# A change to a kernel

A Trainium2 kernel in raw Bass. Each change is traced through the code before it is run; then its result is given, and at the end why.

## The inputs

From the reference program:

~~~python
D_MODEL = 1024
BATCH = 1
SEQ = 256
DEPTH = 2
GRID_W = 64
CTX_LEN = 256
N_MIXERS = 2
HEAD_SIZE = 64
N_HEADS = D_MODEL // HEAD_SIZE
DECAY_LORA = 64
ICLR_LORA = 64
VRES_LORA = 32
GATE_LORA = 128
GN_EPS = 64e-5
N_DIR = 2
CHUNK = 128
SG_GROUPS = 16
SG_FFN = 4 * D_MODEL
SG_HALF = SG_FFN // 2
N_EXPERTS = 16
N_EXPERT_GROUPS = 4
TOP_K = 2
EXPERT_FFN = 512
N_MOD = 6
NORM_EPS = 1e-6
LN_EPS = 1e-5
kernel_name = "hybrid_rwkv7_chunksgu_groupmoe_prefix"
~~~

The reference program's inputs, by name, type and shape:

~~~text
x: float32 [1, 256, 1024]
c: float32 [1, 1024]
ctx: float32 [1, 256, 1024]
c_ctx: float32 [1024]
w_mod: float32 [2, 1024, 6144]
b_mod: float32 [2, 6144]
norm1_g: float32 [2, 1024]
norm2_g: float32 [2, 1024]
rw_mu: float32 [1, 6, 1024]
rw_wr: float32 [1, 1024, 1024]
rw_wk: float32 [1, 1024, 1024]
rw_wv: float32 [1, 1024, 1024]
rw_wo: float32 [1, 1024, 1024]
rw_w0: float32 [1, 2, 1024]
rw_w1: float32 [1, 2, 1024, 64]
rw_w2: float32 [1, 2, 64, 1024]
rw_a0: float32 [1, 2, 1024]
rw_a1: float32 [1, 2, 1024, 64]
rw_a2: float32 [1, 2, 64, 1024]
rw_v0: float32 [0, 1024]
rw_v1: float32 [0, 1024, 32]
rw_v2: float32 [0, 32, 1024]
rw_g1: float32 [1, 1024, 128]
rw_g2: float32 [1, 128, 1024]
rw_kk: float32 [1, 1024]
rw_ka: float32 [1, 1024]
rw_rk: float32 [1, 16, 64]
rw_lnx_g: float32 [1, 1024]
rw_lnx_b: float32 [1, 1024]
sg_w_in: float32 [1, 1024, 4096]
sg_b_in: float32 [1, 4096]
sg_ln_g: float32 [1, 2048]
sg_ln_b: float32 [1, 2048]
sg_w_s: float32 [1, 16, 128, 128]
sg_b_s: float32 [1, 16, 128]
sg_w_out: float32 [1, 2048, 1024]
w_router: float32 [1024, 16]
router_bias: float32 [16]
ex_w_gate: float32 [2, 16, 1024, 512]
ex_w_up: float32 [2, 16, 1024, 512]
ex_w_down: float32 [2, 16, 512, 1024]
final_g: float32 [1024]
~~~

## The kernel

This version passes the check below. Parts that the changes do not touch are left out, as marked.

~~~python
import concourse.bass as bass
from concourse import mybir
from contextlib import ExitStack
from math import exp
F32 = mybir.dt.float32
ACT = mybir.ActivationFunctionType
ALU = mybir.AluOpType
AX = mybir.AxisListType
P = 128
D = 1024
KT = D // P
T = 256
NT = T // P
HEADS, HS = 16, 64
GRID_W = 64
EXPERTS, FFN = 16, 512
# ... lines 17 to 22 left out
UNIT = 4096
RING = 6
DECAY = exp(-0.5)
LEVELS = [2, 4, 8, 16, 32, 64]
def bc(ap, dim, shape):
    return ap.unsqueeze(dim).broadcast_to(shape)
def build(nc, A, out):
    ctx = ExitStack()
    with ctx:
        def sem(name):
            return ctx.enter_context(nc.semaphore(name))
        ARENA = 53184
        arena = ctx.enter_context(nc.sbuf_tensor("arena", [P, ARENA], F32))
        psum = ctx.enter_context(nc.psum_tensor("psum", [P, 8 * 512], F32))
        def bank(i):
            return psum[:, 512 * i:512 * i + 512]
# ... lines 39 to 54 left out
        ident = keep(P)
        ones = keep(P)
        xT = keep(KT, T)
        cols = keep(3, P)
        modc = keep(2, 48, 2)
        silc = keep(KT, 32)
        modsel = keep(2)
        gs = keep(5, KT)
        epsc = keep(4)
        tie = keep(16)
        before = keep(P)
        iota = keep(P)
        wr = keep(KT, EXPERTS)
        rbias = keep(EXPERTS)
        route = keep(512)
# ... lines 70 to 77 left out
        fin_cols, bu_cols = cols[:, 0, 104:112], cols[:, 0, 112:128]
# ... lines 79 to 90 left out
        V = rw(4, D)
# ... lines 92 to 99 left out
        bonus = rw(NT, HEADS)
        Yacc = rw(NT, D)
        TEMP_AT = rw.at
        wo = [arena[:, KEEP_END + UNIT * s:KEEP_END + UNIT * (s + 1)] for s in range(2)]
        kk_tmp = [tanw, loa]
        lora1 = arena[:, TEMP_AT - NT * D:TEMP_AT + 1024].rearrange("p (w k c) -> p w k c", w=3, c=P)
        pj = Place(TEMP_AT + 1024)
        hT = pj(KT, 2 * T)
        xx = pj(KT, 2 * T)
        xj = [pj(KT, 2 * T), pj(KT, 2 * T)]
        slots2 = [pj(UNIT), pj(UNIT)]
        xtok = arena[:, pj.at - 4 * UNIT:pj.at - 3 * UNIT].rearrange("p (t d) -> p t d", d=D)
        xcT = xx[:, 0:4, :].rearrange("p a b -> p (a b)").rearrange("p (k t) -> p k t", t=T)
        sq0 = xx[:, 4:8, :].rearrange("p a b -> p (a b)").rearrange("p (k t) -> p k t", t=T)
        crow = arena[0:16, pj.at - UNIT + 384:pj.at - UNIT + 512]
        prow = arena[:, pj.at - UNIT:pj.at - UNIT + 3 * P].rearrange("p (a b) -> p a b", b=P)
        modrow0 = arena[:, pj.at - UNIT + 512:pj.at - UNIT + 512 + 1024].rearrange("p (a b) -> p a b", b=512)
        rs0 = [arena[:, pj.at - 3 * UNIT + T * i:pj.at - 3 * UNIT + T * i + T] for i in range(2)]
        ck = Place(TEMP_AT)
        AT, BT, KTl, RT = ck(KT, P), ck(KT, P), ck(KT, P), ck(KT, P)
        Btok, Ktok = ck(D), ck(D)
        buf1, buf2 = ck(HEADS, P), ck(HEADS, P)
        X, XT, T1 = ck(HEADS, P), ck(HEADS, P), ck(HEADS, P)
        sig, icl, D0, D1, E2 = ck(KT, P), ck(KT, P), ck(KT, P), ck(KT, P), ck(KT, P)
# ... lines 124 to 131 stand in the diff
        rs = mx(T)
        gm = Place(mx.at)
        h2tok = mx(NT, D)
# ... lines 135 to 152 left out
        cst = sem("constants_made")
        rows_in, x_in, small_in, lora1_in, lora2_in = map(sem, ("rows_in", "x_in", "small_in", "lora1_in", "lora2_in"))
        rows_T, cols_ready, sil_ready = sem("rows_transposed"), sem("cols_ready"), sem("silu_ready")
        x_T, xT_ready = sem("x_transposed"), sem("xT_ready")
# ... lines 157 to 163 stand in the diff
        kk_raw, kk_sq, kk_ss, kk_mx, kk_rt, kk_ready = map(sem, ("kk_raw", "kk_squares", "kk_sums", "kk_max", "kk_root", "kk_ready"))
        z_mm, z_sig, lmid_r, d0_r, e_r = map(sem, ("z_done", "z_sigmoid", "mid_ready", "log_excl", "exps_ready"))
        til_r, prod_r, bon_mm, bon_ev = map(sem, ("tilde_ready", "bonus_prod", "bonus_done", "bonus_added"))
        bk_T, bk_tok = sem("tok_transposed"), sem("tok_ready")
        pr_mm, pr_ev = sem("pairs_done"), sem("pairs_masked")
        w1_mm, w1_ev = sem("w1_done"), sem("w1_ready")
        y1_mm, y1_ev = sem("y1_done"), sem("y1_added")
        xt2_r, tp_mm, tp_ev = sem("xt2_ready"), sem("x_transpose"), sem("xt_ready")
        t1_mm, t1_ev, x_mm, x_ev = map(sem, ("merge_nx", "merge_nx_masked", "merge_xnx", "merge_x_ready"))
# ... lines 173 to 183 stand in the diff
                 self.hidden, self.hidden_turned, self.hidden_ready, self.down, self.out, self.scattered) = (
                    sem(f"{name}_{x}") for x in (
                        "picked", "pick_turned", "gates_turned", "gathered", "staged", "gate_done", "up_done", "silu_done",
                        "hidden_done", "hidden_turned", "hidden_ready", "down_done", "out_ready", "scattered"))
        moe_s = [Pass(f"moe{l}") for l in range(2)]
        more_in = [sem(f"moe{l}_more_weights") for l in range(2)]
        gm_in = sem("gmlp_rows_in")
        u_pj, u_gl, v_pj, v_add, v_gl, v_ln0, v_sd, v_ln, ws_tr, ws_ev, sp_mm, sp_ev, go_mm = map(sem, (
# ... lines 192 to 200 left out
        STEPS = [(d, c) for d in range(2) for c in ((0, 1, 2, 3) if d == 0 else (1, 0, 3, 2))]
# ... lines 202 to 212 left out
        def _(sp):
# ... lines 214 to 216 left out
            for i, name in enumerate(("c", "c_ctx")):
                src = A[name].rearrange("a b -> (a b)") if len(A[name].shape) == 2 else A[name]
                sp.dma_start(crow[8 * i:8 * i + 8, :], src.rearrange("(r p) -> r p", p=P)).then_inc(c_in, 16)
            for u in range(12):
                if u == RING:
                    for i, name in enumerate(("ctx", "x")):
                        sp.dma_start(xtok[:, 2 * i:2 * i + 2, :], A[name][0].rearrange("(t p) d -> p t d", p=P)).then_inc(x_in, 16)
                if u >= RING:
                    sp.wait_ge(mod_done, u - RING + 1)
                unit(U_MOD0 + u, A["w_mod"][0].rearrange("(k p) (u f) -> u p k f", p=P, f=512)[u])
            for n, (w, h) in enumerate([(w, h) for w in ("rw_wk", "rw_wv", "rw_wr") for h in range(2)]):
                if n == 1:
                    sp.wait_ge(mod_cols, 12)
                if n >= 2:
                    sp.wait_ge(pj_mm, 4 * (n - 1))
                sp.dma_start(slots2[n % 2].rearrange("p (k f) -> p k f", f=512),
                             A[w][0].rearrange("(k p) (h f) -> h p k f", p=P, f=512)[h]).then_inc(pslot[n % 2], 16)
# ... lines 234 to 245 left out
            sp.wait_ge(til_r, 8)
# ... lines 247 to 253 stand in the diff
                src = [A["ex_w_gate"][l].rearrange("(i e) (k p) f -> i e p k f", p=P, e=2),
                       A["ex_w_up"][l].rearrange("(i e) (k p) f -> i e p k f", p=P, e=2),
                       A["ex_w_down"][l].rearrange("(i e) (k p) f -> i e p k f", p=P, e=2)]
                used = (moe_s[l].gate, moe_s[l].up, moe_s[l].down)
# ... lines 258 to 264 stand in the diff
                            sp.wait_ge(*freed[n - RING])
# ... lines 266 to 290 left out
            for u in range(4):
                freed[U_WIN + u] = (u_pj, 4 * (u + 1))
# ... lines 293 to 299 stand in the diff
                    sp.wait_ge(freed[U_MOD1 + u - RING], n_more + PAIRS)
# ... lines 301 to 374 left out
        def _(act):
# ... lines 376 to 391 left out
            def mod_rows(l, us):
                rows = (modrow0, modrow1)[l]
                for u in us:
                    act.wait_ge(mod_done, 12 * l + u + 1)
                    if u >= 2:
                        act.wait_ge(mod_cols, 12 * l + u - 1)
                    act.copy(rows[:, u % 2, :], bank(5 + u % 2)).then_inc(mod_row, 1)
# ... lines 399 to 403 left out
            mod_rows(0, range(2, 8))
            for b in range(8):
# ... lines 406 to 419 stand in the diff
            for q in range(27):
                act.wait_ge(pj_mm, q + 1)
                src = bank(q % 7)
                if q == 24:
                    act.wait_ge(kk_ready, 1)
                if q < 8:
                    ins = act.copy(kT[:, q, :], src)
                elif q < 16:
                    hf, t = (q - 8) // 4, (q - 8) % 4
                    ins = act.copy(V[:, t, 512 * hf:512 * hf + 512], src)
                elif q < 24:
                    ins = act.copy(rT[:, q - 16, :], src[:, 0:T])
                elif q == 24:
                    ins = act.activation(tanw, src, ACT.Tanh)
                elif q == 25:
                    ins = act.copy(loa, src)
# ... lines 436 to 443 stand in the diff
                act.activation(icl[:, m, :], bank(5 + 2 * (m // 4))[:, P * (m % 4):P * (m % 4) + P], ACT.Sigmoid,
                               bias=a0_cols[d][:, m:m + 1]).then_inc(z_sig, 1)
            def decays(n, m):
# ... lines 447 to 450 left out
                act.activation(sig[:, m, :], bank(1 + 2 * (m // 4))[:, P * (m % 4):P * (m % 4) + P], ACT.Sigmoid,
                               bias=w0_cols[d][:, m:m + 1]).then_inc(z_sig, 1)
            def scales(n):
                act.wait_ge(lmid_r, 2 * n + 2)
                if n:
                    act.wait_ge(s_mid, n)
                act.activation(smid, lmid, ACT.Exp, scale=-DECAY).then_inc(e_r, 1)
                act.activation(send[n % 2], lend, ACT.Exp, scale=-DECAY).then_inc(e_r, 1)
                act.wait_ge(d0_r, n + 1)
                act.activation(E2, D1, ACT.Exp, scale=DECAY).then_inc(e_r, 1)
# ... lines 461 to 466 stand in the diff
                decays(0, m)
            scales(0)
            for n, (d, c) in enumerate(STEPS):
                more, last = n + 1 < len(STEPS), n % 4 == 3
# ... lines 471 to 479 left out
                for i in range(6):
                    for g in range(4):
                        act.wait_ge(tp_mm, 24 * n + 4 * i + g + 1)
                        dst = X if i == 0 else XT
                        act.copy(dst[:, 4 * g:4 * g + 4, :], bank(2 * g).rearrange("p (a b) -> p a b", b=P)).then_inc(tp_ev, 1)
# ... lines 485 to 499 stand in the diff
                for b in range(4):
                    act.wait_ge(ht_mm, 4 * l + b + 1)
                    act.copy(h2tok[:, b // 2, 512 * (b % 2):512 * (b % 2) + 512], bank(4 + b)).then_inc(ht_r, 1)
# ... lines 503 to 509 left out
            def moe(l):
# ... lines 511 to 517 left out
                with act.Fori(0, MORE) as i:
                    with act.If(n_more > i):
# ... lines 520 to 532 stand in the diff
                               bias=bu_cols[:, m:m + 1]).then_inc(u_gl, 1)
# ... lines 534 to 537 left out
            for b in range(4):
                act.wait_ge(ws_tr, b + 1)
# ... lines 540 to 551 stand in the diff
        @block.vector
        def _(dve):
            steps = [0]
            def link(ins):
                steps[0] += 1
                ins.then_inc(dst, 1)
                dve.wait_ge(dst, steps[0])
            def send_step(ins):
                steps[0] += 1
                ins.then_inc(dst, 1)
            def mods(l):
                dve.wait_ge(mod_cols, 12 * (l + 1))
                dve.wait_ge(cols_ready, 3)
                link(dve.tensor_tensor(modc[:, l, :, :], bank(7)[:, 0:96].rearrange("p (a b) -> p a b", b=2),
                                       bc(bm_cols[l], 2, [P, 48, 2]), ALU.add))
                m = modc[:, l, :, :]
                todo = [(0, m[:, 8:16, 1], n1_cols[0]), (1, m[:, 8:16, 0], n1_cols[0]), (2, m[:, 32:40, 0], n2_cols[0])] if l == 0 \
# ... lines 569 to 602 stand in the diff
                send_step(dve.tensor_tensor(xx[:, a:b, to], H[:, a:b, fr], H[:, a:b, to], ALU.subtract))
                send_step(dve.tensor_scalar(xx[:, a:b, edge], H[:, a:b, edge], -1.0, None, ALU.mult))
# ... lines 605 to 625 left out
                def squares(m):
                    dve.tensor_tensor(kk_tmp[m % 2], kkT[:, m, :], kkT[:, m, :], ALU.mult).then_inc(kk_sq, 1)
# ... lines 628 to 644 left out
            for i, j in enumerate((2, 3, 0, 1, 4, 5)):
                if i == 3:
                    kk_norms()
                if i >= 2:
                    dve.wait_ge(pj_mm, read_by[i - 2])
                lo = T if j in (0, 5) else 0
                for k in range(KT):
# ... lines 652 to 657 stand in the diff
                if part == 0:
                    dve.wait_ge(z_sig, 16 * n + 16)
                    rev = slice(None, None, -1) if d else slice(None)
# ... lines 661 to 695 left out
            for n, (d, c) in enumerate(STEPS):
# ... lines 697 to 733 left out
                for l in range(5):
                    for g in range(4):
                        hd = slice(4 * g, 4 * g + 4)
                        dve.wait_ge(t1_mm, 24 * n + 4 * l + g + 1)
                        dve.tensor_tensor(T1[:, hd, :], bank(2 * g).rearrange("p (a t) -> p a t", t=P),
                                          bc(merge_mask[:, 7 * d + 1 + l, :], 1, [P, 4, P]), ALU.mult).then_inc(t1_ev, 1)
                    for g in range(4):
                        hd = slice(4 * g, 4 * g + 4)
                        dve.wait_ge(x_mm, 24 * n + 4 * l + g + 1)
                        if l == 0:
                            dve.wait_ge(tp_ev, 24 * n + g + 1)
# ... lines 745 to 750 stand in the diff
                    dve.wait_ge(t1_mm, 24 * n + 20 + g + 1)
                    dve.tensor_copy(T1[post, hd, pre], bank(2 * g)[post, :].rearrange("p (a t) -> p a t", t=P)[:, :, pre]).then_inc(t1_ev, 1)
                for g in range(4):
                    hd = slice(4 * g, 4 * g + 4)
                    dve.wait_ge(x_mm, 24 * n + 20 + g + 1)
                    dve.wait_ge(tp_ev, 24 * n + 20 + g + 1)
                    dve.tensor_tensor(XT[pre, hd, post], XT[pre, hd, post],
# ... lines 758 to 763 stand in the diff
                    dve.wait_ge(s_mid, n + 1)
                    link(dve.tensor_tensor(tmp, psum[:, 3072:4096].rearrange("p (k t) -> p k t", t=P),
                                           bc(hones, 1, [P, KT, P]), ALU.mult))
                    link(dve.tensor_tensor(tmp, tmp, S, ALU.add))
                    dve.tensor_tensor(S, tmp, bc(send[n % 2], 2, [P, KT, P]), ALU.mult).then_inc(s_ev, 1)
                    dve.wait_ge(s_ev, ns + 1)
                if lat:
# ... lines 771 to 814 stand in the diff
                dve.wait_ge(cst, CONSTS[0])
                R = route
                M, wts = R[:, 384:416], R[:, 416:448]
# ... lines 818 to 847 left out
                dve.tensor_tensor(sel_e, sel_e, bc(R[:, 96:104], 2, [P, 8, 4]), ALU.mult).then_inc(m_r, 1)
                dve.wait_ge(m_r, l + 1)
                w3, rk = wts.rearrange("p (t e) -> p t e", e=16), R[:, 448:480]
                link(dve.tensor_tensor(wts, M, R[:, 0:32], ALU.mult))
                link(dve.tensor_reduce(R[:, 104:106], w3, AX.X, ALU.add))
# ... lines 853 to 862 stand in the diff
                link(dve.tensor_tensor_scan(cum, ones[:, 0:16], extra, 0.0, ALU.mult, ALU.add))
                four, lots = R[:, 208:212], R[:, 212:220]
                link(dve.tensor_tensor(four, cum[:, 15:16].broadcast_to([P, MORE]), iota[:, 0:2 * MORE:2], ALU.is_gt))
# ... lines 866 to 921 left out
                dve.tensor_copy(ye, psum[:, 3072:4096]).then_inc(Q.out, 1)
# ... lines 923 to 928 stand in the diff
                with dve.Fori(0, MORE) as i:
                    with dve.If(n_more > i):
                        choose_further(Q, i)
                        pair(Q, i + PAIRS)
# ... lines 933 to 946 stand in the diff
                dve.wait_ge(v_pj, q + 1)
# ... lines 948 to 961 left out
            for g in range(VG):
# ... lines 963 to 975 stand in the diff
                for i in range(k):
                    mm = pe.matmul(dest, lhs(i), rhs(i), start=(i == 0), stop=(i == k - 1))
                return mm
# ... lines 979 to 988 left out
            def mod_turn(l, u):
                pe.wait_ge(mod_row, 12 * l + u + 1)
                for m in range(4):
                    j = 4 * u + m
                    mm = pe.matmul(bank(7)[:, 2 * j:2 * j + 2], (modrow0, modrow1)[l][:, u % 2, P * m:P * m + P], modsel,
# ... lines 994 to 999 stand in the diff
            pe.wait_ge(dst, 1)
            for u in range(12):
# ... lines 1002 to 1004 left out
                if u == 1:
                    pe.wait_ge(rows_in, 16 * 13)
# ... lines 1007 to 1012 stand in the diff
                    for b in range(8):
                        if b >= 4:
                            pe.wait_ge(xT_ready, b - 3)
                        for a in range(2):
                            for t in range(2):
                                k = 2 * (b % 4) + a
# ... lines 1019 to 1038 stand in the diff
            def kk_sum(m):
# ... lines 1040 to 1043 left out
            q = 0
# ... lines 1045 to 1055 stand in the diff
                w = slot(2 + hf)
                for t in range(4):
                    pe.wait_ge(pj_ev, q - 6)
                    product(bank(q % 7), lambda k: xj[1][:, k, P * t:P * t + P], lambda k: w[:, k, :], KT).then_inc(pj_mm, 1)
# ... lines 1060 to 1093 left out
            for n, (d, c) in enumerate(STEPS):
# ... lines 1095 to 1109 left out
                def by_head(at, m, left, right, with_state, done):
                    if with_state is not None:
                        pe.matmul(psum[:, at + P * m:at + P * m + P], with_state[:, m, :], S[:, m, :], start=True, stop=False,
                                  skip_group_check=True)
                    for h in (2 * m, 2 * m + 1):
                        mm = pe.matmul(psum[:, at + 64 * h:at + 64 * h + 64], left[:, place(h), :], right[:, 64 * h:64 * h + 64],
                                       start=with_state is None, stop=True, skip_group_check=with_state is not None)
                    if m % 4 == 3:
                        mm.then_inc(done, 1)
# ... lines 1119 to 1214 left out
                if lat:
                    pe.wait_ge(u_ev, 2 * n + 2)
                    for m in range(8):
                        by_head(2048, m, buf2, U, None, y_mm)
            pe.wait_ge(y_ev, 4)
            pe.wait_ge(s_ev, 6)
            for m in range(8):
# ... lines 1222 to 1235 stand in the diff
                w = wo[m // 4].rearrange("p (k f) -> p k f", f=512)
# ... lines 1237 to 1246 stand in the diff
                        mm = pe.transpose(bank(4 + b)[:, P * a:P * a + P],
                                          h2T[:, 4 * (b % 2) + a, P * (b // 2):P * (b // 2) + P], ident)
                    mm.then_inc(ht_mm, 1)
                pe.wait_ge(m_r, l + 1)
                M = [route[:, 384 + 16 * t:400 + 16 * t] for t in range(2)]
                R = bank(3)
# ... lines 1253 to 1333 left out
            norm(2, sq)
            router(0, 2)
# ... lines 1336 to 1344 stand in the diff
                w = ring[n % RING].rearrange("p (k f) -> p k f", f=512)
                product(bank(m // 2)[:, T * (m % 2):T * (m % 2) + T], lambda k: w[:, k, P * (m % 4):P * (m % 4) + P],
                        lambda k: h2T[:, k, :], KT).then_inc(u_pj, 1)
# ... lines 1348 to 1372 left out
            for u in range(4):
# ... lines 1374 to 1377 left out
                for m in range(KT):
                    for k in range(4):
                        mm = pe.matmul(bank(m // 2)[:, T * (m % 2):T * (m % 2) + T], w[:, k, P * m:P * m + P],
# ... lines 1381 to 1393 stand in the diff
                        k = 4 * j + a
# ... lines 1395 to 1414 left out
~~~

## The check

Each version is built for the chip and then run in the instruction-level simulator with its race detector on. The run must end, and the outputs must be finite and agree with the reference within bounds. A version can fail by a data race, a semaphore race, a deadlock, NaN or inf, wrong values, a read of memory that it has not written, or a refusal by the build. The simulator fills memory that was never written with NaN and refuses most reads of bytes that still belong to an earlier tile.

## Change 1, to the kernel above

~~~diff
--- before.py
+++ after.py
@@ -124,8 +124,10 @@
         W, U, S = ck(D), ck(D), ck(KT, P)
         yo = Place(TEMP_AT)
         lng, lnb = yo(D), yo(D)
-        ysq, gT, ygT = yo(NT, D), yo(KT, T), yo(KT, T)
+        ysq = yo(NT, D)
         ym, yv, yr = yo(NT * HEADS), yo(NT * HEADS), yo(NT * HEADS)
+        gT, ygT = yo(KT, T), yo(KT, T)
+        yb = [E2.rearrange("p k t -> p (k t)"), D0.rearrange("p k t -> p (k t)")]
         mx = Place(RING_AT + RING * UNIT)
         h2T = mx(KT, T)
         sq = mx(KT, T)
@@ -157,7 +159,8 @@
         loaded = [sem(f"unit_loaded{s}") for s in range(RING)]
         mod_done, mod_row, mod_cols = sem("mod_unit_done"), sem("mod_row_ready"), sem("mod_cols_done")
         c_in, c_T, silc0 = sem("c_in"), sem("c_transposed"), sem("silu_zeros")
-        n_sq, n_ss, n_rt, n_h = sem("norm_squares"), sem("norm_sum"), sem("norm_root"), sem("norm_ready")
+        n_sq, n_ss, n_rt, n_m, n_h = map(sem, ("norm_squares", "norm_sum", "norm_root", "norm_scaled", "norm_ready"))
+        mods_r, x_tile = sem("mods_ready"), sem("x_tile_updated")
         dst = sem("dve_step")
         xj_ready, pj_mm, pj_ev = sem("mix_ready"), sem("proj_done"), sem("proj_evacuated")
         pslot = [sem("proj_loaded0"), sem("proj_loaded1")]
@@ -173,11 +176,11 @@
         u_mm, u_ev, y_mm, y_ev, s_mm, s_ev, s_mid = map(sem, (
             "u_done", "u_ready", "y_done", "y_added", "state_done", "state_next", "state_mid"))
         wo_in, ln_in = sem("wo_in"), sem("lnx_in")
-        g_mm, g_ev, var_r, sd_r, y_r, y_T, yg_r, o_mm, x_r = map(sem, (
-            "gate_done", "gate_ready", "var_ready", "sd_ready", "y_normed", "y_transposed", "yg_ready", "mixer_out_done", "x_mixed"))
-        lg_mm, sc_r, m_r, rank_mm, ht_mm, ht_r, plan_r, moe_x = map(sem, (
+        g_mm, g_ev, var_r, sd_r, y_r, y_T, yg_r, o_mm = map(sem, (
+            "gate_done", "gate_ready", "var_ready", "sd_ready", "y_normed", "y_transposed", "yg_ready", "mixer_out_done"))
+        lg_mm, sc_r, m_r, rank_mm, ht_mm, ht_r, plan_r = map(sem, (
             "logits_done", "scores_ready", "choice_ready", "ranks_done", "h_tok_transposed", "h_tok_ready",
-            "plan_ready", "x_after_moe"))
+            "plan_ready"))
         class Pass:
             def __init__(self, name):
                 (self.picked, self.turned, self.given, self.gathered, self.staged, self.gate, self.up, self.silu,
@@ -247,7 +250,7 @@
             for h in range(2):
                 sp.dma_start(wo[h].rearrange("p (k f) -> p k f", f=512),
                              A["rw_wo"][0].rearrange("(k p) (h f) -> h p k f", p=P, f=512)[h]).then_inc(wo_in, 16)
-            sp.wait_ge(y_ev, 4)
+            sp.wait_ge(xt2_r, 32)
             sp.dma_start(lng, A["rw_lnx_g"][0].partition_broadcast(P)).then_inc(ln_in, 16)
             sp.dma_start(lnb, A["rw_lnx_b"][0].partition_broadcast(P)).then_inc(ln_in, 16)
             def experts(l):
@@ -258,7 +261,12 @@
                 def fetch(j, e, i, done):
                     s = ring[(U_EX[l] + 2 * j + e) % RING]
                     sp.dma_start(s.rearrange("p (k f) -> p k f", f=src[j].shape[-1]), src[j][i, e]).then_inc(done, 16)
-                for j in range(3):
+                if l == 0:
+                    sp.wait_ge(y_T, 4)
+                    sp.wait_ge(g_mm, 4)
+                for j in ((1, 2, 0), (0, 1, 2))[l]:
+                    if l == 0 and j == 0:
+                        sp.wait_ge(o_mm, 8)
                     for e in range(2):
                         n = U_EX[l] + 2 * j + e
                         if l == 1:
@@ -293,7 +301,6 @@
                 freed[U_WIN + 4 + u] = (v_pj, 2 * (u + 1))
                 freed[U_WOUT + u] = (go_mm, u + 1)
             freed[U_WS] = (ws_tr, 4)
-            sp.wait_ge(x_r, 1)
             n_more = experts(0)
             for u in range(12):
                 if u < RING:
@@ -406,14 +413,34 @@
                 act.wait_ge(x_T, 4 * b + 4)
                 dst = xcT if b < 4 else xT
                 act.copy(dst[:, 2 * (b % 4):2 * (b % 4) + 2, :], bank(b % 4).rearrange("p (a t) -> p a t", t=T)).then_inc(xT_ready, 1)
-            mod_rows(0, range(8, 12))
-            def norm(q, src, sqb, rsb):
-                act.activation(sqb, src, ACT.Square).then_inc(n_sq, 1)
+            def squares(q, src, sqb):
+                for k in range(KT):
+                    if q >= 2:
+                        act.wait_ge(x_tile, 8 * (q - 2) + k + 1)
+                    act.activation(sqb[:, k, :], src[:, k, :], ACT.Square).then_inc(n_sq, 1)
+            def root(q, rsb):
                 act.wait_ge(n_ss, q + 1)
                 act.activation(rsb, bank(0)[:, 0:T], ACT.Sqrt, bias=epsc[:, 0:1], scale=1.0 / D).then_inc(n_rt, 1)
+            def norm(q):
+                squares(q, xT, sq)
+                root(q, rs)
+            def shifted(q, shift):
+                for k in range(KT):
+                    act.wait_ge(n_m, 8 * (q - 2) + k + 1)
+                    act.activation(h2T[:, k, :], h2T[:, k, :], ACT.Identity, bias=shift[:, k:k + 1]).then_inc(n_h, 1)
+            mod_rows(0, range(8, 9))
             act.wait_ge(xT_ready, 8)
-            norm(0, xcT, sq0, rs0[0])
-            norm(1, xT, sq0, rs0[1])
+            squares(0, xcT, sq0)
+            mod_rows(0, range(9, 10))
+            root(0, rs0[0])
+            squares(1, xT, sq0)
+            mod_rows(0, range(10, 11))
+            root(1, rs0[1])
+            mod_rows(0, range(11, 12))
+            act.wait_ge(mods_r, 3)
+            for k in range(KT):
+                act.activation(hT[:, k, 0:T], hT[:, k, 0:T], ACT.Identity, bias=modc[:, 0, k:k + 1, 1],
+                               scale=gs[:, 0, k:k + 1]).then_inc(n_h, 1)
             def kk_root(m):
                 act.wait_ge(kk_mx, m + 1)
                 act.activation(kk_tmp[m % 2], kk_tmp[m % 2], ACT.Sqrt).then_inc(kk_rt, 1)
@@ -436,8 +463,8 @@
                 else:
                     ins = act.activation(sigg, src[:, 0:T], ACT.Sigmoid)
                 ins.then_inc(pj_ev, 1)
-                if 10 <= q < 18:
-                    kk_root(q - 10)
+                if 9 <= q < 17:
+                    kk_root(q - 9)
             def rates(n, m):
                 d = STEPS[n][0]
                 act.wait_ge(z_mm, 4 * n + m // 4 + 1)
@@ -461,6 +488,9 @@
                 act.activation(D0, D0, ACT.Exp, scale=-DECAY).then_inc(e_r, 1)
                 act.wait_ge(e_r, 5 * n + 3)
                 act.activation(D1, D1, ACT.Exp, scale=-DECAY).then_inc(e_r, 1)
+            def y_root(t, count):
+                act.wait_ge(var_r, count)
+                act.activation(yr[:, HEADS * t:HEADS * t + HEADS], yv[:, HEADS * t:HEADS * t + HEADS], ACT.Sqrt).then_inc(sd_r, 1)
             for m in range(8):
                 rates(0, m)
             for m in range(8):
@@ -485,15 +515,17 @@
                         if i == 0 and more:
                             decays(n + 1, 2 * g)
                             decays(n + 1, 2 * g + 1)
-                    if i == 4 and more:
-                        scales(n + 1)
+                    if i == 4:
+                        if more:
+                            scales(n + 1)
+                        else:
+                            y_root(1, 1)
                 for hf in range(2):
                     act.wait_ge(u_mm, 2 * n + hf + 1)
                     act.copy(U[:, 512 * hf:512 * hf + 512], bank(2 + hf)).then_inc(u_ev, 1)
             act.wait_ge(g_mm, 4)
             act.copy(gT, psum[:, 2048:4096].rearrange("p (k t) -> p k t", t=T)).then_inc(g_ev, 1)
-            act.wait_ge(var_r, 1)
-            act.activation(yr, yv, ACT.Sqrt).then_inc(sd_r, 1)
+            y_root(0, 2)
             def router(l):
                 act.wait_ge(lg_mm, l + 1)
                 act.activation(route[:, 0:32], bank(1)[:, 0:32], ACT.Sigmoid).then_inc(sc_r, 1)
@@ -520,13 +552,14 @@
                         act.wait_ge(Q.turned, i + 5)
                         act.copy(giveT[:, 0, :], bank(4)[:, 0:T]).then_inc(Q.given, 1)
                         pair(Q, i + PAIRS)
-            act.wait_ge(x_r, 1)
-            norm(2, xT, sq, rs)
+            norm(2)
+            shifted(2, modc[:, 0, 24:32, 0])
             router(0)
             moe(0)
             mod_rows(1, range(12))
-            act.wait_ge(moe_x, 8)
-            norm(3, xT, sq, rs)
+            norm(3)
+            act.wait_ge(mods_r, 5)
+            shifted(3, modc[:, 1, 0:8, 0])
             for m in range(16):
                 act.wait_ge(u_pj, m // 2 * 2 + 2)
                 act.activation(uT[:, m, :], bank(m // 2)[:, T * (m % 2):T * (m % 2) + T], ACT.Gelu,
@@ -540,12 +573,11 @@
                 act.copy(wsT[:, 4 * b:4 * b + 4, :], bank(b).rearrange("p (a j) -> p a j", j=P)).then_inc(ws_ev, 1)
             act.wait_ge(v_ln0, 2)
             act.activation(rstd, mv[:, :, 1], ACT.Sqrt, bias=epsc[:, 2:3]).then_inc(v_sd, 1)
-            act.wait_ge(x_r, 2)
-            norm(4, xT, sq, rs)
+            norm(4)
+            shifted(4, modc[:, 1, 24:32, 0])
             router(1)
             moe(1)
-            act.wait_ge(moe_x, 16)
-            norm(5, xT, sq, rs)
+            norm(5)
             for t in range(2):
                 act.wait_ge(f_T, 2 * t + 2)
                 act.copy(tok_out[:, t, :], psum[:, 1024 + 1024 * t:2048 + 1024 * t]).then_inc(f_ev, 1)
@@ -569,34 +601,29 @@
                     else [(3, m[:, 8:16, 0], n1_cols[1]), (4, m[:, 32:40, 0], n2_cols[1])]
                 for i, sc, g in todo:
                     ins = dve.scalar_tensor_tensor(out=gs[:, i, :], in0=sc, scalar=1.0, in1=g, op0=ALU.add, op1=ALU.mult)
-                    send_step(ins)
-                dve.wait_ge(dst, steps[0])
+                    ins.then_inc(mods_r, 1)
+                dve.wait_ge(mods_r, (3, 5)[l])
             def normed(q, src, dest, rsb):
                 dve.wait_ge(n_rt, q + 1)
                 link(dve.reciprocal(rsb, rsb))
                 link(dve.tensor_tensor(dest, src, bc(rsb, 1, [P, KT, T]), ALU.mult))
-            def modulated(dest, scale, shift):
+            def norm(q, scale):
+                dve.wait_ge(n_rt, q + 1)
+                link(dve.reciprocal(rs, rs))
+                dve.wait_ge(x_tile, 8 * (q - 1))
                 for k in range(KT):
-                    if shift is None:
-                        ins = dve.tensor_scalar(dest[:, k, :], dest[:, k, :], scale[:, k:k + 1], None, ALU.mult)
-                    else:
-                        ins = dve.tensor_scalar(dest[:, k, :], dest[:, k, :], scale[:, k:k + 1], shift[:, k:k + 1], ALU.mult, ALU.add)
-                    if k < KT - 1:
-                        send_step(ins)
-                dve.wait_ge(dst, steps[0])
-                ins.then_inc(n_h, 1)
-            def norm(q, src, dest, scale, shift, rsb):
-                normed(q, src, dest, rsb)
-                modulated(dest, scale, shift)
+                    dve.scalar_tensor_tensor(out=h2T[:, k, :], in0=xT[:, k, :], scalar=scale[:, k:k + 1], in1=rs,
+                                             op0=ALU.mult, op1=ALU.mult).then_inc(n_m if q < 5 else n_h, 1)
             dve.memset(silc, 0.0).then_inc(silc0, 1)
             dve.wait_ge(cst, CONSTS[0])
             link(dve.tensor_reduce(modsel, ident.rearrange("p (j w) -> p w j", w=32)[:, 0:2, :], AX.X, ALU.add))
             normed(0, xcT, hT[:, :, 0:T], rs0[0])
             normed(1, xT, hT[:, :, T:2 * T], rs0[1])
             mods(0)
-            modulated(hT[:, :, 0:T], gs[:, 0, :], modc[:, 0, 0:8, 1])
-            modulated(hT[:, :, T:2 * T], gs[:, 1, :], modc[:, 0, 0:8, 0])
-            dve.wait_ge(n_h, 2)
+            for k in range(KT):
+                dve.tensor_scalar(hT[:, k, T:2 * T], hT[:, k, T:2 * T], gs[:, 1, k:k + 1], modc[:, 0, k:k + 1, 0],
+                                  ALU.mult, ALU.add).then_inc(n_h, 1)
+            dve.wait_ge(n_h, 16)
             H, Hh = hT, KT // 2
             for a, b, to, fr, edge in ((0, Hh, slice(1, T), slice(0, T - 1), slice(0, 1)),
                                        (Hh, KT, slice(0, T - 1), slice(1, T), slice(T - 1, T))):
@@ -652,6 +679,35 @@
                     dve.scalar_tensor_tensor(out=xj[i % 2][:, k, lo:2 * T], in0=xx[:, k, lo:2 * T],
                                              scalar=mu_cols[j][:, k:k + 1], in1=H[:, k, lo:2 * T],
                                              op0=ALU.mult, op1=ALU.add).then_inc(xj_ready, 1)
+            def y_norm(t, part):
+                hd = slice(HEADS * t, HEADS * t + HEADS)
+                by_head = lambda v: v.rearrange("p (h c) -> p h c", c=HS)
+                Y, Yh, Yq = Yacc[:, t, :], by_head(Yacc[:, t, :]), by_head(ysq[:, t, :])
+                dve.wait_ge(dst, steps[0])
+                if part == 0:
+                    dve.wait_ge(y_ev, 4 - t)
+                    link(dve.tensor_reduce(ym[:, hd], Yh, AX.X, ALU.add))
+                    link(dve.tensor_scalar(ym[:, hd], ym[:, hd], 1.0 / HS, None, ALU.mult))
+                    send_step(dve.tensor_tensor(Yh, Yh, bc(ym[:, hd], 2, [P, HEADS, HS]), ALU.subtract))
+                elif part == 1:
+                    link(dve.tensor_tensor(Yq, Yh, Yh, ALU.mult))
+                    send_step(dve.tensor_reduce(yv[:, hd], Yq, AX.X, ALU.add))
+                elif part == 2:
+                    dve.tensor_scalar(yv[:, hd], yv[:, hd], 1.0 / HS, 64e-5, ALU.mult, ALU.add).then_inc(var_r, 1)
+                elif part == 3:
+                    dve.wait_ge(sd_r, 2 - t)
+                    link(dve.reciprocal(yr[:, hd], yr[:, hd]))
+                    send_step(dve.tensor_tensor(Yh, Yh, bc(yr[:, hd], 2, [P, HEADS, HS]), ALU.mult))
+                else:
+                    link(dve.tensor_tensor(Y, Y, lng, ALU.mult))
+                    dve.tensor_tensor(Y, Y, yb[t], ALU.add).then_inc(y_r, 1)
+            def y_bonus(t):
+                dve.wait_ge(til_r, 8)
+                dve.wait_ge(bon_ev, 4 - t)
+                dve.wait_ge(ln_in, 32)
+                link(dve.tensor_tensor(yb[t].rearrange("p (h c) -> p h c", c=HS), V[:, 2 + t, :].rearrange("p (h c) -> p h c", c=HS),
+                                       bc(bonus[:, t, :], 2, [P, HEADS, HS]), ALU.mult))
+                send_step(dve.tensor_tensor(yb[t], yb[t], lnb, ALU.add))
             def prepare(n, part):
                 d, c = STEPS[n]
                 lat, nl, tok = c >= 2, lat_before(n), slice(P * c, P * c + P)
@@ -745,6 +801,10 @@
                         dve.tensor_tensor(X[:, hd, :], X[:, hd, :], bank(2 * g + 1).rearrange("p (a t) -> p a t", t=P), ALU.add).then_inc(x_ev, 1)
                     if more:
                         prepare(n + 1, l)
+                    elif l < 3:
+                        y_norm(1, l)
+                    else:
+                        y_bonus(l - 3)
                 pre, post = halves(d)
                 for g in range(4):
                     hd = slice(4 * g, 4 * g + 4)
@@ -758,6 +818,9 @@
                                       bank(2 * g + 1)[pre, :].rearrange("p (a t) -> p a t", t=P)[:, :, post], ALU.add).then_inc(x_ev, 1)
                 if more:
                     prepare(n + 1, 5)
+                else:
+                    y_norm(1, 3)
+                    y_norm(1, 4)
                 if not last:
                     tmp = Btok.rearrange("p (k t) -> p k t", t=P)
                     dve.wait_ge(s_mm, 2 * ns + 2)
@@ -771,44 +834,20 @@
                     dve.wait_ge(y_mm, 2 * nl + 2)
                     dve.wait_ge(y1_ev, nl + 1)
                     dve.tensor_tensor(Yacc[:, c - 2, :], Yacc[:, c - 2, :], psum[:, 2048:3072], ALU.add).then_inc(y_ev, 1)
-            dve.wait_ge(y_ev, 4)
-            Yh = Yacc.rearrange("p t (h c) -> p (t h) c", c=HS)
-            Yq = ysq.rearrange("p t (h c) -> p (t h) c", c=HS)
-            NH = NT * HEADS
-            dve.wait_ge(u_ev, 16)
-            link(dve.tensor_reduce(ym, Yh, AX.X, ALU.add))
-            link(dve.tensor_scalar(ym, ym, 1.0 / HS, None, ALU.mult))
-            link(dve.tensor_tensor(Yh, Yh, bc(ym, 2, [P, NH, HS]), ALU.subtract))
-            link(dve.tensor_tensor(Yq, Yh, Yh, ALU.mult))
-            link(dve.tensor_reduce(yv, Yq, AX.X, ALU.add))
-            dve.tensor_scalar(yv, yv, 1.0 / HS, 64e-5, ALU.mult, ALU.add).then_inc(var_r, 1)
-            dve.wait_ge(sd_r, 1)
-            link(dve.reciprocal(yr, yr))
-            link(dve.tensor_tensor(Yh, Yh, bc(yr, 2, [P, NH, HS]), ALU.mult))
-            dve.wait_ge(ln_in, 32)
-            link(dve.tensor_tensor(Yacc, Yacc, bc(lng, 1, [P, NT, D]), ALU.mult))
-            link(dve.tensor_tensor(Yacc, Yacc, bc(lnb, 1, [P, NT, D]), ALU.add))
-            dve.wait_ge(bon_ev, 4)
-            link(dve.tensor_tensor(Yq, V[:, 2:4, :].rearrange("p t (h c) -> p (t h) c", c=HS),
-                                   bc(bonus.rearrange("p t h -> p (t h)"), 2, [P, NH, HS]), ALU.mult))
-            dve.tensor_tensor(Yacc, Yacc, ysq, ALU.add).then_inc(y_r, 1)
+            for part in range(5):
+                y_norm(0, part)
             for b in range(4):
                 dve.wait_ge(y_T, b + 1)
                 dve.wait_ge(g_ev, 1)
                 dve.tensor_tensor(ygT[:, 2 * b:2 * b + 2, :], bank(b).rearrange("p (a t) -> p a t", t=T),
                                   gT[:, 2 * b:2 * b + 2, :], ALU.mult).then_inc(yg_r, 1)
-            def residual(src, gate, s, q0, done, fin):
+            def residual(src, gate, s, q0, done):
                 for m in range(KT):
                     dve.wait_ge(s, q0 + (m // 2 * 2 + 2 if done else 1))
-                    ins = dve.scalar_tensor_tensor(out=xT[:, m, :], in0=src(m), scalar=gate[:, m:m + 1], in1=xT[:, m, :],
-                                                   op0=ALU.mult, op1=ALU.add)
-                    if m < KT - 1:
-                        send_step(ins)
-                    else:
-                        dve.wait_ge(dst, steps[0])
-                        ins.then_inc(fin, 1)
+                    dve.scalar_tensor_tensor(out=xT[:, m, :], in0=src(m), scalar=gate[:, m:m + 1], in1=xT[:, m, :],
+                                             op0=ALU.mult, op1=ALU.add).then_inc(x_tile, 1)
             halfbank = lambda b0: (lambda m: bank(b0 + m // 2)[:, T * (m % 2):T * (m % 2) + T])
-            residual(halfbank(4), modc[:, 0, 16:24, 0], o_mm, 0, True, x_r)
+            residual(halfbank(4), modc[:, 0, 16:24, 0], o_mm, 0, True)
             def router(l):
                 dve.wait_ge(small_in, 32)
                 dve.wait_ge(sc_r, l + 1)
@@ -853,10 +892,14 @@
                 link(dve.reciprocal(R[:, 106:108], R[:, 104:106]))
                 link(dve.tensor_tensor(w3, w3, bc(R[:, 106:108], 2, [P, 2, 16]), ALU.mult))
                 dve.wait_ge(rank_mm, l + 1)
-                Rk, cnt, extra, cum = R[:, 128:160], R[:, 160:176], R[:, 176:192], R[:, 192:208]
+                Rk = R[:, 128:160]
                 link(dve.tensor_copy(R[:, 128:176], bank(3)[:, 0:48]))
                 link(dve.scalar_tensor_tensor(out=rk, in0=Rk, scalar=1.0, in1=M, op0=ALU.add, op1=ALU.mult))
                 link(dve.tensor_scalar(rk, rk, -1.0, None, ALU.add))
+            def plan_further(l):
+                R = route
+                M, wts = R[:, 384:416], R[:, 416:448]
+                Rk, cnt, extra, cum = R[:, 128:160], R[:, 160:176], R[:, 176:192], R[:, 192:208]
                 link(dve.tensor_scalar(extra, cnt, float(SLOTS), None, ALU.is_gt))
                 for n in range(2 * SLOTS, T, SLOTS):
                     link(dve.scalar_tensor_tensor(out=extra, in0=cnt, scalar=float(n), in1=extra, op0=ALU.is_gt, op1=ALU.add))
@@ -923,6 +966,7 @@
             def moe(l):
                 Q = moe_s[l]
                 choose(Q)
+                plan_further(l)
                 with dve.Fori(0, PAIRS) as i:
                     pair(Q, i)
                 n_more = further(dve, l)
@@ -933,14 +977,12 @@
                 for m in range(KT):
                     dve.wait_ge(Q.scattered, n_more + PAIRS)
                     dve.scalar_tensor_tensor(out=xT[:, m, :], in0=halfbank(0)(m), scalar=modc[:, l, 40 + m:41 + m, 0], in1=xT[:, m, :],
-                                             op0=ALU.mult, op1=ALU.add).then_inc(moe_x, 1)
-            dve.wait_ge(x_r, 1)
-            norm(2, xT, h2T, gs[:, 2, :], modc[:, 0, 24:32, 0], rs)
+                                             op0=ALU.mult, op1=ALU.add).then_inc(x_tile, 1)
+            norm(2, gs[:, 2, :])
             router(0)
             moe(0)
             mods(1)
-            dve.wait_ge(moe_x, 8)
-            norm(3, xT, h2T, gs[:, 3, :], modc[:, 1, 0:8, 0], rs)
+            norm(3, gs[:, 3, :])
             dve.wait_ge(gm_in, 64)
             for q in range(8):
                 u, t = q // 2, q % 2
@@ -963,13 +1005,11 @@
                 dve.wait_ge(sp_mm, g // 2 * 2 + 2)
                 dve.wait_ge(u_gl, g + 1)
                 dve.tensor_tensor(uT[:, g, :], uT[:, g, :], bank(4 + g // 2 % 4)[:, T * (g % 2):T * (g % 2) + T], ALU.mult).then_inc(sp_ev, 1)
-            residual(halfbank(0), modc[:, 1, 16:24, 0], go_mm, 3, False, x_r)
-            dve.wait_ge(x_r, 2)
-            norm(4, xT, h2T, gs[:, 4, :], modc[:, 1, 24:32, 0], rs)
+            residual(halfbank(0), modc[:, 1, 16:24, 0], go_mm, 3, False)
+            norm(4, gs[:, 4, :])
             router(1)
             moe(1)
-            dve.wait_ge(moe_x, 16)
-            norm(5, xT, h2T, fin_cols, None, rs)
+            norm(5, fin_cols)
         @block.tensor
         def _(pe):
             def product(dest, lhs, rhs, k):
@@ -994,6 +1034,11 @@
                                    start=True, stop=True)
                 mm.then_inc(mod_cols, 1)
             pe.wait_ge(cst, CONSTS[0])
+            def norm(q, sqb):
+                for k in range(KT):
+                    pe.wait_ge(n_sq, 8 * q + max(k + 1, 2))
+                    mm = pe.matmul(bank(0)[:, 0:T], ones, sqb[:, k, :], start=(k == 0), stop=(k == KT - 1))
+                mm.then_inc(n_ss, 1)
             pe.wait_ge(c_in, 32)
             pe.transpose(bank(4)[:, 0:16], crow, ident[0:16, 0:16]).then_inc(c_T, 1)
             pe.wait_ge(sil_ready, 2)
@@ -1007,6 +1052,12 @@
                     for i in range(3):
                         n = (P, 96, 48)[i]
                         pe.transpose(bank(0)[:, P * i:P * i + n], prow[0:n, i, :], ident[0:n, 0:n]).then_inc(rows_T, 1)
+                if u == 9:
+                    pe.wait_ge(xT_ready, 8)
+                    norm(0, sq0)
+                if u == 10:
+                    pe.wait_ge(n_rt, 1)
+                    norm(1, sq0)
                 if u == 7:
                     pe.wait_ge(cols_ready, 3)
                     pe.wait_ge(x_in, 32)
@@ -1019,20 +1070,13 @@
                                 pe.transpose(bank(b % 4)[:, T * a + P * t:T * a + P * t + P],
                                              xtok[:, 2 * (b // 4) + t, P * k:P * k + P], ident).then_inc(x_T, 1)
             mod_turn(0, 11)
+            pe.wait_ge(n_rt, 2)
             def modulation1():
                 for u in range(12):
                     mod_unit(1, u)
                     if u:
                         mod_turn(1, u - 1)
                 mod_turn(1, 11)
-            def norm(q, sqb):
-                pe.wait_ge(n_sq, q + 1)
-                product(bank(0)[:, 0:T], lambda k: ones, lambda k: sqb[:, k, :], KT).then_inc(n_ss, 1)
-            pe.wait_ge(xT_ready, 8)
-            norm(0, sq0)
-            pe.wait_ge(n_rt, 1)
-            norm(1, sq0)
-            pe.wait_ge(n_rt, 2)
             def slot(n):
                 pe.wait_ge(pslot[n % 2], 16 * (n // 2 + 1))
                 return slots2[n % 2].rearrange("p (k f) -> p k f", f=512)
@@ -1045,11 +1089,13 @@
             for m in range(8):
                 if m % 4 == 0:
                     w = slot(m // 4)
-                if m == 0:
-                    pe.wait_ge(xj_ready, 8)
                 if q >= 7:
                     pe.wait_ge(pj_ev, q - 6)
-                product(bank(q % 7), lambda k: w[:, k, P * (m % 4):P * (m % 4) + P], lambda k: xj[0][:, k, :], KT).then_inc(pj_mm, 1)
+                for k in range(KT):
+                    if m == 0:
+                        pe.wait_ge(xj_ready, k + 1)
+                    mm = pe.matmul(bank(q % 7), w[:, k, P * (m % 4):P * (m % 4) + P], xj[0][:, k, :], start=(k == 0), stop=(k == KT - 1))
+                mm.then_inc(pj_mm, 1)
                 q += 1
             pe.wait_ge(xj_ready, 16)
             for hf in range(2):
@@ -1222,14 +1268,13 @@
                 mm = pe.matmul(psum[:, 2048 + T * m:2048 + T * m + T], lora2[:, 2, P * m:P * m + P], sigg, start=True, stop=True)
                 if m % 2 == 1:
                     mm.then_inc(g_mm, 1)
-            pe.wait_ge(y_r, 1)
             pe.wait_ge(u_ev, 16)
-            for b in range(4):
-                for a in range(2):
-                    for t in range(2):
-                        k = 2 * b + a
-                        mm = pe.transpose(bank(b)[:, T * a + P * t:T * a + P * t + P], Yacc[:, t, P * k:P * k + P], ident)
-                mm.then_inc(y_T, 1)
+            for t in (1, 0):
+                pe.wait_ge(y_r, 2 - t)
+                for k in range(KT):
+                    mm = pe.transpose(bank(k // 2)[:, T * (k % 2) + P * t:T * (k % 2) + P * t + P], Yacc[:, t, P * k:P * k + P], ident)
+                    if t == 0 and k % 2 == 1:
+                        mm.then_inc(y_T, 1)
             pe.wait_ge(wo_in, 32)
             pe.wait_ge(yg_r, 4)
             for m in range(8):
@@ -1237,10 +1282,12 @@
                 product(bank(4 + m // 2)[:, T * (m % 2):T * (m % 2) + T], lambda k: w[:, k, P * (m % 4):P * (m % 4) + P],
                         lambda k: ygT[:, k, :], KT).then_inc(o_mm, 1)
             def router(l, q):
-                pe.wait_ge(n_h, q + 1)
                 pe.wait_ge(small_in, 32)
-                for t in range(2):
-                    mm = product(bank(1)[:, 16 * t:16 * t + 16], lambda k: h2T[:, k, P * t:P * t + P], lambda k: wr[:, k, :], KT)
+                for k in range(KT):
+                    pe.wait_ge(n_h, 8 * q + k + 1)
+                    for t in range(2):
+                        mm = pe.matmul(bank(1)[:, 16 * t:16 * t + 16], h2T[:, k, P * t:P * t + P], wr[:, k, :],
+                                       start=(k == 0 and t == 0), stop=(k == KT - 1), skip_group_check=True)
                 mm.then_inc(lg_mm, 1)
                 for b in range(4):
                     for a in range(4):
@@ -1336,9 +1383,9 @@
             moe(0)
             modulation1()
             norm(3, sq)
-            pe.wait_ge(n_h, 4)
+            pe.wait_ge(n_h, 32)
             pe.wait_ge(n_rt, 4)
-            pe.wait_ge(moe_x, 8)
+            pe.wait_ge(x_tile, 16)
             for m in range(16):
                 n = U_WIN + m // 4
                 landed(pe, n)
@@ -1381,13 +1428,11 @@
                                        uT[:, 4 * u + k, :], start=(u == 0 and k == 0 and m % 2 == 0), stop=False,
                                        skip_group_check=True)
                 mm.then_inc(go_mm, 1)
-            pe.wait_ge(x_r, 2)
             norm(4, sq)
             router(1, 4)
             moe(1)
-            pe.wait_ge(moe_x, 16)
             norm(5, sq)
-            pe.wait_ge(n_h, 6)
+            pe.wait_ge(n_h, 48)
             for t in range(2):
                 for j in range(2):
                     for a in range(4):
~~~

### Trace

1. Hunks in order.
   - Layout: `ym, yv, yr` move ahead of `gT, ygT`, and `yb` aliases `E2` and `D0`.
   - Semaphores: new `n_m`, `mods_r` and `x_tile`; `x_r` and `moe_x` are removed.
   - SP: `lng`/`lnb` loads wait `xt2_r` 32. `experts(0)` waits `y_T` 4 and `g_mm` 4, fetches j in order 1, 2, 0, and waits `o_mm` 8 for j=0.
   - ACT: squares are counted per tile, norms 0/1 are mixed with `mod_rows(0, 8..11)`, ACT modulates the ctx half of `hT`, `kk_root` comes one q earlier, and `y_root` runs per token tile.
   - DVE: modulation is split with ACT, `y_norm`/`y_bonus` move into step 7, and `x_tile` counts per tile. `plan_further` is split out.
   - PE: `norm(0)` at u == 9 and `norm(1)` at u == 10, inside the mod loop. `xj_ready` is per k, Y transposes are per t, and the router is k-outer.

2. Counts of `n_sq`, `n_ss`, `n_rt`. PE `norm(0)` waits `n_sq` 2, 2, 3, ..., 8, and `norm(1)` waits 10, 10, 11, ..., 16. ACT alone increments it. `sq0` is rewritten by `squares(1)` only after `root(0)`, whose `act.wait_ge(n_ss, q + 1)` shows PE finished reading. Bank 0 is rewritten after `pe.wait_ge(n_rt, 1)`. These counts hold.

3. Could the interleaving deadlock? PE at u=9 needs `xT_ready` 8. ACT makes the eight copies after `mod_rows(0, range(2, 8))`, whose last trip needs `mod_done` 8 and `mod_cols` 6, both reached by u=7. ACT row 8 needs `mod_done` 9 and row 9 needs `mod_done` 10, then `root(0)` needs `n_ss` 1 from u=9. Row 10 needs `mod_done` 11 and `root(1)` needs `n_ss` 2 from u=10. Row 11 needs `mod_done` 12 and `mod_cols` 10. Each is supplied by PE work not waiting on that ACT step, as far as the printed lines show.

4. Which memory is touched earlier than before? The old PE stream ran `norm(0, sq0)` after `mod_turn(0, 11)`, so `n_rt` 1 came after every mod unit had been read. Now `n_rt` 1 follows u == 9. DVE then runs `normed(0, xcT, hT[:, :, 0:T], rs0[0])`, gated by `dve.wait_ge(n_rt, q + 1)`, and writes `hT` while units 10 and 11 are outstanding. Does `hT` share bytes with the ring?

5. Arithmetic in fp32 columns. `pj = Place(TEMP_AT + 1024)` holds `hT`, `xx`, two `xj` and two slots, each 4096, so it ends at TEMP_AT + 1024 + 24576 = TEMP_AT + 25600. With ARENA = 53184, TEMP_AT is at most 27584, and `hT` starts at 28608 or lower.

6. Lower bound of the ring. Visible `keep` calls: 128 + 128 + 2048 + 384 + 192 + 256 + 2 + 40 + 4 + 16 + 128 + 128 + 128 + 16 + 512 = 4110. The definition of `RING_AT` is left out. The ring cannot lie over kept tensors, since mod units would destroy `ident` and `silc`; with `keep` laid from the arena start, as `KEEP_END` followed by `wo` indicates, RING_AT is at least 4110. `mx = Place(RING_AT + RING * UNIT)` gives the ring's end, at least 4110 + 24576 = 28686. So slot 5 ends at least 78 columns past the start of `hT`, in `hT[:, 0, 0:78]`. A smaller TEMP_AT or larger keep area widens the overlap.

7. Who uses slot 5 then? Twelve units pass through six slots. With U_MOD0 a multiple of six, u=11 lands in slot 5; any other offset still makes one of u=6..11 its second user. SP issues u=11 after `mod_done` 6, and PE reads it in the u=11 mod unit, its tail being k=7, f about 434 to 511. DVE's `hT` write waits on `n_rt` 1, which comes from ACT `root(0)` after `n_ss` 1 and `mod_rows(0, range(9, 10))`, so it knows `mod_done` 10 at most. Neither the DMA into slot 5 nor PE's unit 11 read is ordered against it. The Trainium skill's overview says engines run in parallel and unsynchronised access to the same memory is a hazard, so queue order on PE alone cannot protect a DVE write. `mods(0)` waits `mod_cols` 12 but stands after both `normed` calls. The suspicion stays open and becomes a race.

8. Remaining early places. `n_h` 16 is eight from ACT plus eight from DVE; later counts come only after `n_m`, so no other increment can meet that wait. ACT's modulation waits `mods_r` 3, issued after linked `normed` and `modc`. `xj_ready` k+1 matches the DVE order. `kk_root(q - 9)` depends on unseen `kk_sum` calls, so nothing is claimed.

9. Step 7 (c=2). `y_norm(1, 0)` waits `y_ev` 3, reached after step 6 (c=3), and `Yacc[:, 1]` is not updated again. `var_r` 1 then 2 and `sd_r` 1 then 2 match `y_root(1, 1)` and `y_root(0, 2)`. ACT reaches `y_root(1, 1)` after i=4; DVE supplies `var_r` at l=2 and needs i=5 only later, so no cycle. `ysq[:, 1]` lies on `RT` and `lng`/`lnb` on `AT`/`BT`; their last PE reads in step 7 are in left-out lines.

10. Late places. `sq` starts at RING_AT + 26624. With the values above it falls over `gT`, already consumed when `x_tile` 1 arrives; `ygT` starts at TEMP_AT + 6240, about 1000 columns beyond its end. Expert slots 2 to 5 wait `y_T` 4 and `g_mm` 4. `x_tile` targets 8, 16, 24, 32 agree between DVE and ACT, and PE's one wait, for 16, agrees with them. The router opens bank 1 with one start, and later columns find cleared bits and overwrite, as the Trainium skill's PSUM page describes.

11. Weighing. The overlap in steps 5 to 7 rests on the arena bound and the kept total, is missing its ordering on every schedule, and falls in the first phase. The doubts of step 9 come later and are only possible. The forecast is a data race between DVE's early write of `hT` and the last mod unit in ring slot 5, met by its DMA or by PE's read.

Verdict before the run: it fails with a data race (chance of passing: 10 in 100).

### Result

The version failed with a data race.

~~~text
RaceCondition: Single-core race (core 0)
WRITE(arena) without proper synchronization with prior op WRITE(arena) that updates unit_loaded5 to 32, but this WRITE only waited on unit_loaded5 >= 16. The prior op is SDMA packets on HWDGE queue of SP (qSPDynamicHW) engines 0,1,2,3,4,5,6,7,8,9,10,11,12,13,14,15 (#15 on engine 0).
Prior Instruction I-73 :  SP DMACopy wait:S[mod_unit_done]>=6 out=[dt.float32@arena_set+24608:[[53184, 128], [512, 8], [1, 512]]] in=[dt.float32@in_w_mod_set+5632:[[6144, 128], [786432, 8], [1, 512]]] queue=qSPDynamicHW mode=Copy oob_is_err=True cce_op=AluOpType.bypass single_packet=False ant_dge_precooked=True  update:S[unit_loaded5]+=16
Current Instruction I-1905 : DVE TensorTensor wait:S[dve_step]>=2 out=[dt.float32@arena_set+28416:[[53184, 128], [512, 8], [1, 256]]] in=[dt.float32@arena_set+32512:[[53184, 128], [1, 2048]], dt.float32@arena_set+40704:[[53184, 128], [0, 8], [1, 256]]] op=AluOpType.mult  update:S[dve_step]++1
  Fil
~~~

## Trying a fix

Steps 4 to 7 found it. Slot 5 spans columns 24608 to 28703, `hT` starts at 28416: 288 shared. I-73 raises `unit_loaded5` to 32, while I-1905, `normed(0, ...)`, knows only 16. DVE must wait until unit 11 is read, `mod_done` 12; that also covers `normed(1, ...)`.

~~~diff
--- before.py
+++ after.py
@@ -618,4 +618,5 @@
             dve.wait_ge(cst, CONSTS[0])
             link(dve.tensor_reduce(modsel, ident.rearrange("p (j w) -> p w j", w=32)[:, 0:2, :], AX.X, ALU.add))
+            dve.wait_ge(mod_done, 12)
             normed(0, xcT, hT[:, :, 0:T], rs0[0])
             normed(1, xT, hT[:, :, T:2 * T], rs0[1])
~~~

`mod_done` 12 follows PE's read of unit 11, which itself follows the load, so both accesses precede every `hT` write. PE and ACT reach that count without DVE's modulation, since `mods_r` is awaited only after row 11; no cycle appears. Counts 13 to 24 come in `modulation1`, after `moe(0)`, hence after this wait. The main remaining risk is a hidden fault in step 7, where `ysq`, `ym` and `yb` reuse chunk tensors whose readers are partly left out. Chance of passing: 79 in 100.

The patched version passed the check.

The pass confirms that the wait on `mod_done` 12 orders both accesses to slot 5 before DVE's writes, and that it brings no deadlock; the patched version was not run on a chip. The patch cures the fault. It gives up the overlap on DVE of `normed(0, ...)` with mod units 10 and 11 and of `normed(1, ...)` with unit 11, although the tile k=0 alone shares bytes. The early squares, sums and roots stay. The step 7 risk did not show.

## Why change 1 failed

Two accesses to shared bytes, by two engines or by a DMA and an engine that did not issue it, need a semaphore order between them when at least one is a write. The rule comes from the message and from the Trainium skill's overview, which calls unsynchronised concurrent access a real hazard. Before the change, PE's queue placed the first norm after `mod_turn(0, 11)`, so DVE's wait on `n_rt` carried that order. A chip is exposed: nothing orders the DMA, or PE's read of unit 11, against DVE's write (not run).

The trace in hindsight. Steps 4 to 7 decided it and reached the real cause, including the DMA side that the message names.

Step 7's "f about 434 to 511" is false: k=7 begins at 28192, so the overlap is f 224 to 511. The 78 columns of step 6 were a valid lower bound; the true number is 288. Step 10's "about 1000 columns" is false: `sq` ends at 32800 and `ygT` starts at 33632, 832 apart.

Step 6 inferred the left-out `RING_AT`; the message's addresses give 4128. Step 10's slots 2 to 5 rest on the left-out `U_EX`. The patched version's pass settles, for the simulator, the deadlock question of step 3 and the left-out `kk_sum` and `RT`/`AT`/`BT` reads of steps 8 and 9.

To carry over. When a reduction or norm is moved ahead of the last weight units in an engine's stream, list the later writes its semaphore used to release, and compare their addresses with every ring slot still being loaded or read.
